# A change to a kernel

A Trainium2 kernel in raw Bass. Each change is traced through the code before it is run; then its result is given, and at the end why.

## The inputs

From the reference program:

~~~python
D_MODEL = 1024
BATCH = 1
SEQ = 256
DEPTH = 1
HEAD_DIM = 64
DILATED_GROUPS = ((128, 1), (512, 4), (2048, 16))
N_DIL = len(DILATED_GROUPS)
HEADS_PER_GROUP = 8
N_ATTN_HEADS = N_DIL * HEADS_PER_GROUP
ATTN_WIDTH = N_ATTN_HEADS * HEAD_DIM
ATTN_OUT_WIDTH = HEADS_PER_GROUP * HEAD_DIM
ATTN_BLOCK = 128
N_REL_BUCKETS = 32
REL_MAX_DISTANCE = 2048
D_INNER = 2 * D_MODEL
SSM_HEAD_DIM = 64
N_SSM_HEADS = D_INNER // SSM_HEAD_DIM
N_SSM_GROUPS = 4
HEADS_PER_SSM_GROUP = N_SSM_HEADS // N_SSM_GROUPS
D_STATE = 128
CONV_WIDTH = 4
SSD_CHUNK = 128
XBC_WIDTH = D_INNER + 2 * N_SSM_GROUPS * D_STATE
N_BRANCHES = 2
D_FF = -(-8 * D_MODEL // (3 * 256)) * 256
IN_PROJ_WIDTH = 3 * ATTN_WIDTH + D_INNER + XBC_WIDTH + N_SSM_HEADS + N_BRANCHES * D_MODEL
EPS = 1e-6
DEPTH_2 = 4
GRID_W = 64
CTX_LEN = 256
N_MIXERS = 3
D_FF_2 = 4 * D_MODEL
GLA_HEADS = 4
GLA_KEY_DIM = D_MODEL // 2
GLA_VAL_DIM = D_MODEL
GLA_DK = GLA_KEY_DIM // GLA_HEADS
GLA_DV = GLA_VAL_DIM // GLA_HEADS
def setup_inputs(seed=0):
    out = dict(first_inputs(seed))
    for name, value in second_inputs(seed + 1).items():
        if name != "x":
            out[name + "_2"] = value
    return out
def setup_inputs(seed=0):
    import zlib
    import numpy as np
    out = dict(_drawn_inputs(seed))
    spreads = {}
    factors = {'norm1_w': 2.782,
     'conv_b': 3.427,
     'ssm_norm_w': 4.72,
     'norm2_w': 3.795,
     'g_norm_mix_2': 5.091,
     'g_norm_mlp_2': 3.401,
     'gla_b_g_2': 4.261,
     'gla_g_head_2': 8.0,
     'conv_b_pw1_2': 43.289,
     'conv_b_dw_2': 37.326,
     'conv_ln_g_2': 43.538,
     'conv_ln_b_2': 178.795,
     'conv_b_pw2_2': 64.0,
     'attn_g_q_2': 28.379,
     'attn_g_k_2': 25.991,
     'd_skip': 2.9}
    for name, (base, spread) in spreads.items():
        noise = np.random.default_rng([zlib.crc32(name.encode()), seed]).standard_normal(out[name].shape)
        drawn = base * np.exp(spread * noise) if base else spread * noise
        out[name] = __import__('jax').numpy.asarray(drawn.astype(out[name].dtype))
    for name, factor in factors.items():
        out[name] = (out[name] * factor).astype(out[name].dtype)
    return out
~~~

## The kernel

This version passes the check below. Parts that the changes do not touch are left out, as marked.

~~~python
from contextlib import ExitStack
import numpy as np
import concourse.bass as bass
from concourse import mybir
F32 = mybir.dt.float32
F32R = mybir.dt.float32r
ALU = mybir.AluOpType
ACT = mybir.ActivationFunctionType
AX = mybir.AxisListType
P = 128
D = 1024
KC = D // P
S = 256
# ... lines 14 to 17 left out
RAW = 4
SPL = 2
MODU = 24
GAPM = 2
# ... lines 22 to 27 left out
HD = 64
GROUP_HEADS = 8
# ... lines 30 to 41 left out
FC = FF // P
XC = XBC // P
LAYERS = 4
FF2 = 4 * D
GH = 4
DV = 256
GCH = 64
TAPS = 31
# ... lines 50 to 53 left out
def layout(items):
    at, n = {}, 0
    for name, w in items:
        at[name] = (n, w)
        n += w
    return at, n
VEC, NVEC = layout([
    ("norm1", KC), ("norm2", KC), ("final", KC), ("conv_w", 4 * XC), ("conv_b", XC), ("dskip", DI // P),
# ... lines 62 to 68 stand in the diff
    c = np.zeros((P, NCST), np.float32)
    def put(name, a):
# ... lines 71 to 105 left out
    half = HD // 2
# ... lines 107 to 117 left out
        self.eng, self.sems, self.n = eng, sems, {}
    def value(self, key):
        return self.n.get(key, 0)
    def next(self, name, k=1, key=None):
        key = key or "w " + name
        self.n[key] = self.n.get(key, 0) + k
        return self.sems[name], self.value(key)
    def made(self, name, k=1):
        self.n["m " + name] = self.n.get("m " + name, 0) + k
        return self.sems[name], k
    def answered(self, made, taken):
        return self.sems[taken], self.value("m " + made)
    def own(self, name):
        return self.sems[name], self.value("m " + name)
# ... lines 132 to 138 stand in the diff
    "turned_taken", "values_ready",
    "y_gated", "gates_used", "dt_abs", "dt_log", "dta_ready", "sums_ready", "xs_turned", "xs_taken", "b_turned", "b_taken",
# ... lines 141 to 147 stand in the diff
def unit_plan():
    u = []
    def run(what, n):
        u.extend((what, k) for k in range(n))
# ... lines 152 to 211 left out
    if what in ("q", "k", "v"):
# ... lines 213 to 222 left out
def mod_first(layer, m):
    return 18 if m >= 18 else 0
def mod_last(layer, m):
    return m in (17, MODU - 1)
G1W = 48
def used(what):
    rows = {"attn_branch": 4, ("ffn_out", 2): FC - 2 * KC}.get(what, KC)
# ... lines 230 to 233 left out
def places(ring):
    split = [p for p, (what, k) in enumerate(ring) if not is_mod(what)]
    plain = [p for p, (what, k) in enumerate(ring) if is_mod(what)]
    at = {}
    for n, p in enumerate(split):
        what, k = ring[p]
# ... lines 240 to 248 left out
    b.vec = sb(ctx, "vec", [P, NVEC])
# ... lines 250 to 254 left out
    b.part = [sb(ctx, f"part{i}", [P, T2]) for i in range(4)]
    b.rstd = sb(ctx, "rstd", [P, T2])
    b.cond = sb(ctx, "cond", [P, KC, 32 + COND])
    b.modrow = sb(ctx, "modrow", [P, UC])
    b.mod = [sb(ctx, f"mod{i}", [P, 2 * MODC]) for i in range(2)]
    b.modg = [sb(ctx, f"modg{i}", [P, 2 * KC * 2]) for i in range(2)]
    b.sg = [sb(ctx, f"sg{i}", [P, T2]) for i in range(2)]
    b.small = sb(ctx, "small", [P, 64])
    with ExitStack() as one:
        b.xn1 = [sb(one, f"xn1{n}", [P, KC, S], F32R) for n in ("hi", "lo")]
# ... lines 265 to 304 left out
        b.go = sb(st, "go", [P, 4, DV])
# ... lines 306 to 324 left out
    b.bank = [ctx.enter_context(nc.psum_tensor(f"bank{i}", [P, 512], F32)) for i in range(8)]
# ... lines 326 to 334 left out
def turns_of_first():
    return sum(len(turned_groups(qt)) for _, qt in PAIRS)
# ... lines 337 to 339 left out
def chunks_of(n):
# ... lines 341 to 346 stand in the diff
    if n < 6:
        return b.sg[n - 4][:].rearrange("p (a t) -> p a t", t=S)
# ... lines 349 to 383 left out
def loads(nc, b, dram, R, sp):
# ... lines 385 to 388 left out
    sp.dma_start(b.vec[:, 0:KC], dram["vec"][:, 0:KC]).then_inc(R.sems["first_loaded"], 16)
    wall, ring = dram["wall"], dram["ring"]
    split, plain, at = places(ring)
# ... lines 392 to 396 left out
                sp.wait_ge(R.sems["mod_rows"], plain.index(before) + 1)
            else:
                sp.wait_ge(R.sems["lo_ready"], split.index(before) + 1)
# ... lines 400 to 404 left out
                sp.wait_ge(R.sems["chunk_taken"], 2 * at[("mlp_in", block[0][1] - 1), 0] + 2)
            if n >= 2:
                sp.wait_ge(R.sems["mod_multiplied"], n - 1)
# ... lines 408 to 410 left out
            sp.dma_start(b.vec[:, KC:NVEC], dram["vec"][:, KC:NVEC]).then_inc(R.sems["params_loaded"], 16)
# ... lines 412 to 422 left out
def products(nc, b, R, pe, ring):
    mm = nc.tensor.matmul
    g = {"chunks": 0, "unit": 0, "norms": 0, "mods": 0}
    split, plain, at = places(ring)
    bank = b.bank
    cst = lambda name: b.cst[:, CST[name][0]:CST[name][0] + CST[name][1]]
    ident, ones, tri = cst("ident"), cst("ones"), cst("tri")
    def three(out, w, x, first, last):
        (wh, wl), (xh, xl) = w, x
        mm(out, wh, xh, start=first, stop=False)
# ... lines 433 to 441 stand in the diff
                pe.wait_ge(*R.next("chunk_taken", both))
            out = bank[2 * s + c]
            if not tokens_out:
# ... lines 445 to 450 stand in the diff
                tiles = t // P // 2
                for a in range(tiles):
                    o = (c * tiles + a) * P
                    for k in range(kc):
                        last = three(out[:, a * UC:(a + 1) * UC], [h[:, k0 + k, o:o + P] for h in x],
                                     [w[s][:, k, :] for w in (b.whi, b.wlo)], k == 0, k == kc - 1)
            last.then_inc(*R.made("chunk_ready", both))
            g["chunks"] += both
            if between and c == 0:
                between()
        g["unit"] += 1
    def first_units(x, tokens, kc=KC, tail=4, single=False):
        columns = [(n, c) for n in range(2) for c in range(1 if single and not n else 2)]
        made = lambda n: 2 if single and not n else 1
# ... lines 465 to 491 left out
            pe.wait_ge(R.sems["chunk_taken"], g["chunks"] - 1)
# ... lines 493 to 501 left out
    def mods(layer, n, bank_of_sums, first):
        for _ in range(n):
            m = g["mods"]
            pos = plain[m]
            assert ring[pos] == (("mod", layer), m - plain_blocks(layer))
            w = b.raw[pos % RAW]
            if m == 0:
                pe.wait_ge(R.sems["cond_ready"], 1)
            place, size, groups = together(m)
            if m > plain_blocks(layer) + first:
                if place == 0:
                    mod_sums(m - 1, layer, bank_of_sums)
            elif m:
                pe.wait_ge(*R.next("mod_taken"))
            pe.wait_ge(R.sems[f"raw_loaded{pos % RAW}"], 16 * (pos // RAW + 1))
            for kk in range(KC):
                strip = 32 * (kk % 4)
                last = mm(bank_of_sums[strip:strip + 32, 0:UC], b.cond[:, kk, COND - 2 * place:COND - 2 * place + 32],
                          w[:, kk, :], start=(place == 0 and kk < 4), stop=(place == size - 1 and kk >= 4))
            last.then_inc(*R.made("mod_rows"))
            g["mods"] += 1
    def mod_sums(m, layer, bank_of_sums):
        place, size, groups = together(m)
        assert place == size - 1
        pe.wait_ge(R.sems["mod_rows_taken"], groups + 1)
        o = UC + 4 * (m - place - plain_blocks(layer))
        out = bank_of_sums[:, o:o + 4 * size].rearrange("p (m c s) -> p m c s", c=2, s=2)
        for c in range(2):
            last = mm(out[:, :, c, :], b.modrow[:, c * P:(c + 1) * P], cst("stripe")[:, 0:2 * size], start=True, stop=True)
        last.then_inc(*R.made("mod_ready"))
    def group_sums(n):
        done = R.value("m group_summed")
        pe.wait_ge(R.sems["mod_multiplied"], VGROUP * (done + 1))
        pe.wait_ge(R.sems["group_rows"], done // VGROUPS)
# ... lines 536 to 540 left out
    def group_turn():
        pe.wait_ge(*R.next("group_rows"))
        pe.wait_ge(*R.next("mod_taken"))
# ... lines 544 to 546 left out
        last.then_inc(*R.made("group_ready"))
    def stage(n, x, t, fresh=False, beside=None, between=None, ahead=0, **kw):
        for k in range(n):
            what, number = ring[split[g["unit"] - max(ahead - k, 0)]]
            if k >= ahead:
                unit(x, t, fresh=fresh and k == 0, between=between and (lambda: between(k)), **kw)
            if beside:
                beside(k)
# ... lines 555 to 562 stand in the diff
                group_sums(m // VSTEP - 1)
            if layer < LAYERS - 1 and m == VSPAN + 1:
                group_turn()
    def keep_on(n, out):
        for _ in range(n):
            mm(out[:, :], ones, cst("restart"), start=True, stop=True)
    def norm_sum(t, n=KC, within=None):
# ... lines 570 to 573 left out
        mm(bank[4][:, 0:t], ones, b.part[2][:, 0:t], start=True, stop=False)
        if within:
# ... lines 576 to 588 stand in the diff
    for gr in range(NG):
        last = mm(bank[(4, 6, 7)[gr]][0:GROUP_HEADS, 0:384], b.relb[:, gr * GROUP_HEADS:(gr + 1) * GROUP_HEADS],
                  b.rel[:, 0:384], start=True, stop=True)
    last.then_inc(*R.made("rel_rows"))
    stage(6, b.xn1, S)
    stage(6, b.xn1, S, tokens_out=True)
    pe.wait_ge(R.sems["chunk_taken"], 2 * at["z"])
    pe.wait_ge(R.sems["mod_taken"], 1)
    def beside(before):
        for k in range(8):
            s = g["unit"] % SPL
            pe.wait_ge(*R.next("lo_ready"))
# ... lines 601 to 614 left out
        for _ in range(n):
# ... lines 616 to 621 left out
        for odd, gr, o, col in PIECES:
# ... lines 623 to 631 left out
    def values(n):
# ... lines 633 to 635 left out
            pe.wait_ge(R.sems["part_ready"], KC + j)
        tiles = [(gr, kt) for gr in range(NG) for kt in range(qt + 1)]
        for i, (gr, kt) in enumerate(tiles):
            for odd in range(2):
                base, col = HD * odd, (gr * GROUP_HEADS + 2 * j + odd) * HD
# ... lines 641 to 683 left out
    stage(4, b.ao, S, kc=4, fresh=True)
    stage(12, b.xn1, S)
    stage(1, b.xn1, S, tokens_out=True)
    pe.wait_ge(R.sems["chunk_taken"], 2 * at["gates"])
# ... lines 688 to 736 left out
        last = mm(bank[6][:, ct * 64 + 32:ct * 64 + 64], ones, b.dt[:, 2, ct, :], start=True, stop=True)
    last.then_inc(*R.made("sums_ready"))
    for gr in range(SSM_G):
        last = nc.tensor.transpose(bank[7][:, gr * P:(gr + 1) * P], b.bc[:, gr, 0:P], ident)
# ... lines 741 to 770 left out
    stage(1, b.big, S, fresh=True)
    group_sum(3)
    stage(3, b.big, S)
    stage(4, b.big, S, k0=KC, fresh=True)
    stage(4, b.big, S, fresh=True)
# ... lines 776 to 778 left out
        stage(n, b.xn1, S, fresh=(p == 0))
        stage(4, b.big, S, kc=n, fresh=True)
# ... lines 781 to 793 left out
    def gla(i, t):
        last_layer = i == LAYERS - 1
        gate_bank, turn_bank, o_bank = bank[4], bank[5], bank[6:8]
# ... lines 797 to 829 left out
        pe.wait_ge(R.sems["chunk_taken"], 2 * at[("gla_qk", i // 3)])
        stage(2, b.xn, asked(i), beside=first_gates, ahead=1)
        stage(2, b.xn, T2)
        stage(4, b.xn, T2, tokens_out=True, beside=first_weights)
        for _ in slow_unit(b.xn, t):
            pass
        pe.wait_ge(R.sems["chunk_taken"], 2 * at[("gla_r", i // 3)])
# ... lines 837 to 891 left out
        pe.wait_ge(R.sems["chunk_taken"], 2 * at[("gla_out", i // 3)])
# ... lines 893 to 902 left out
            pe.wait_ge(R.sems["chunk_taken"], 2 * (at["pw1"] + k + 1))
# ... lines 904 to 925 left out
        stage(8, b.xn, T2, between=join_before, beside=depthwise_before, ahead=2)
# ... lines 927 to 942 left out
        for _ in first_units(b.xn, (T2, T2)):
# ... lines 944 to 1003 left out
                pe.wait_ge(R.sems["part_lo"], parts_before + j - 1)
# ... lines 1005 to 1013 left out
            pe.wait_ge(R.sems["chunk_taken"], 2 * at["att_v"])
# ... lines 1015 to 1017 left out
        stage(2, b.xn, T2, beside=heads_before, ahead=2)
        stage(3, b.xn, T2, beside=lambda k: heads_before(2 + k))
        stage(1, b.xn, T2, tokens_out=True, between=heads_and_scores)
# ... lines 1021 to 1031 left out
                pe.wait_ge(R.sems["chunk_taken"], 2 * at["att_out"])
# ... lines 1033 to 1040 left out
        stage(4, b.xn, T2, fresh=True)
# ... lines 1042 to 1074 left out
def splits_and_functions(nc, b, R, act, ring):
    fn = nc.scalar.activation
    g = {"unit": 0, "taken": 0, "part": 0}
    blocks, plain, at = places(ring)
    bank = b.bank
    def tables():
        nc.scalar.preload_act_table_set("natural_log_exp_and_others")
    def split():
        u = g["unit"]
        pos = blocks[u]
        act.wait_ge(R.sems[f"raw_loaded{pos % RAW}"], 16 * (pos // RAW + 1))
        if u >= SPL:
            act.wait_ge(*R.next("chunk_ready", 2, "hl_free"))
        rows, cols = used(ring[pos][0])
        nc.scalar.copy(b.whi[u % SPL][:, rows, cols], b.raw[pos % RAW][:, rows, cols]).then_inc(*R.made("hi_ready"))
        g["unit"] += 1
    def split_half(half):
        u = g["unit"]
        pos = blocks[u]
# ... lines 1094 to 1100 stand in the diff
    def part(dst, src=None, width=None, by_chunk=None):
        if by_chunk is None:
            act.wait_ge(*R.next("part_ready"))
        else:
            act.wait_ge(R.sems["chunk_taken"], by_chunk)
        src = b.part[g["part"] % 4][:, 0:width] if src is None else src
        nc.scalar.copy(dst, src).then_inc(*R.made("part_hi"))
        g["part"] += 1
    def chunk():
        act.wait_ge(*R.next("chunk_ready", 1, "evac"))
    def room():
        act.wait_ge(R.sems["chunk_taken"], R.value("evac") + (-2))
    def stage(n, body=None, last=False, ahead=False, skip=-1, made=0):
        for k in range(n):
            if not (last and k == n - 1) and not (ahead and k == (1 if n > 1 else -1)) and k != skip and k >= made:
                split()
            if body is None:
                R.n["evac"] = R.n.get("evac", 0) + 2
            else:
                body(k)
            g["taken"] += 1
# ... lines 1122 to 1127 left out
    def taken_squares(t, half=True, tabled=False):
# ... lines 1129 to 1135 left out
                act.wait_ge(R.sems["chunk_taken"], R.value("evac"))
                square(2 * k + c, b.x[:, 2 * k + c, 0:t], t)
        return body
    def rstd(t, width, ahead=True):
# ... lines 1140 to 1143 left out
    def rstd_of(t, width):
        act.wait_ge(*R.next("sum_ready"))
        fn(b.rstd[:, 0:t], bank[4][:, 0:t], ACT.Ln, bias=b.small[:, 63:64], scale=1.0 / width) \
            .then_inc(*R.made("stat_read"))
        act.wait_ge(*R.own("stat_read"))
        fn(b.rstd[:, 0:t], b.rstd[:, 0:t], ACT.Exp, scale=-0.5).then_inc(*R.made("rstd_ready"))
# ... lines 1150 to 1163 stand in the diff
    fn(b.small[:, 0:16], b.vec[:, cv:cv + 16], ACT.Sigmoid).then_inc(*R.made("gate_ready"))
    stage(18)
    def z_column(c):
        chunk()
        nc.scalar.copy(b.z[:, 2 * (g["taken"] - at["z"]) + c, :], bank[2 + c][:, 0:S]).then_inc(*R.made("fill_taken"))
    def copy_normaliser():
        act.wait_ge(*R.next("norm_ready"))
        nc.scalar.copy(b.sg[0][:, 0:S], bank[5][:, S:T2]).then_inc(*R.made("norm_copied"))
    tables()
    for n, (j, qt) in enumerate(PAIRS):
# ... lines 1174 to 1176 left out
        for odd in range(2):
            col = 2 * (n % 2) + odd
# ... lines 1179 to 1221 left out
    fn(ab, ab, ACT.Exp, scale=-1.0).then_inc(*R.made("act_step"))
    act.wait_ge(*R.own("act_step"))
    fn(ab, ab, ACT.Ln, bias=1.0).then_inc(*R.made("dt_log"))
# ... lines 1225 to 1251 left out
        fn(r, r, ACT.Exp, scale=-0.5).then_inc(*R.made("rstd_ready"))
# ... lines 1253 to 1302 left out
    stage(8, branches, made=2)
    for c in range(6, KC):
        part(b.big[0][:, c, :], width=S)
    stage(4, taken_squares(S, half=False))
    tables()
    rstd(S, D, ahead=False)
# ... lines 1309 to 1317 left out
        fn(dst, src, ACT.Ln, bias=bias, scale=1.0 / D).then_inc(*R.made(taken))
        act.wait_ge(*R.own(taken))
        return fn(dst, dst, ACT.Exp, scale=-0.5)
# ... lines 1321 to 1326 left out
            act.wait_ge(R.sems["chunk_taken"], R.value("evac"))
# ... lines 1328 to 1375 left out
    def gla(i, t):
        last_layer = i == LAYERS - 1
# ... lines 1378 to 1385 left out
        def decays(h, d):
# ... lines 1387 to 1391 left out
            fn(z, z, ACT.Exp, scale=1.0 / 16).then_inc(*R.made("kd_exp"))
        def turned(h, d):
            act.wait_ge(*R.next("kdt_ready"))
            nc.scalar.copy(turned_keys(b, h, d), bank[5][:].rearrange("p (a t) -> p a t", t=P)) \
                .then_inc(*R.made("kdt_taken"))
        def output_norm(h, half):
            act.wait_ge(*R.next("o_ready"))
            at = 4 * h + 2 * half
            for tt in range(2):
                fn(b.modrow[:], bank[6 + half][:, tt * DV:(tt + 1) * DV], ACT.Square,
                   accum_out=b.small[:, at + tt:at + tt + 1]).then_inc(*R.made("act_step"))
                act.wait_ge(*R.own("act_step"))
            fn(b.small[:, 16 + at:18 + at], b.small[:, at:at + 2], ACT.Ln, bias=b.small[:, 63:64], scale=1.0 / DV) \
# ... lines 1405 to 1411 stand in the diff
        def gated_parts(c, n, waits):
            for fc in range(c, c + n):
                act.wait_ge(*R.next("ot_taken", waits if fc == c else 1))
                nc.scalar.copy(b.xn[0][:, fc, 0:t], b.silu[:, fc, 0:t]).then_inc(*R.made("part_hi"))
# ... lines 1416 to 1426 left out
        stage(1, ahead=True)
        stage(4, beside_qk, skip=0)
# ... lines 1429 to 1433 left out
        for h in range(GH):
            ahead = h + 1 < GH
            tables()
            if h:
                output_norm(h - 1, 0)
# ... lines 1439 to 1447 stand in the diff
            if ahead:
                log_gate(h + 1, 1)
                decays(h + 1, 1)
# ... lines 1451 to 1457 stand in the diff
        output_norm(GH - 1, 0)
        gated_parts(6, 2, 1 if last_layer else 3)
        stage(4, taken_squares(t, half=not last_layer), ahead=True)
    def conv():
        def glu(k):
# ... lines 1463 to 1468 left out
            fn(b.sg[0][:], bank_of(1)[:], ACT.Sigmoid, bias=b.vec[:, bg:bg + 1]).then_inc(*R.made("gate_ready"))
# ... lines 1470 to 1479 left out
        stage(8, glu, ahead=True)
# ... lines 1481 to 1486 left out
        act.wait_ge(R.sems["part_lo"], R.value("m part_hi"))
# ... lines 1488 to 1497 left out
                act.wait_ge(R.sems["part_lo"], R.value("m part_hi") + (-3))
# ... lines 1499 to 1504 left out
        stage(4, taken_squares(T2, tabled=True), ahead=True)
    def attention():
# ... lines 1507 to 1520 left out
                act.wait_ge(R.sems["chunk_taken"], R.value("evac"))
                fn(b.part[n][:], b.aqk[:, c, :], ACT.Square).then_inc(*R.made("head_squares"))
        def exponent(n):
# ... lines 1524 to 1528 left out
            for odd in range(2):
                col = 2 * (n % 2) + odd
# ... lines 1531 to 1536 left out
        stage(2, head_squares, ahead=True)
# ... lines 1538 to 1561 left out
        rstd(t, D, ahead=paired(i, 1))
# ... lines 1563 to 1574 left out
def halves_and_mixes(nc, b, R, pool, ring, dram):
    tt = nc.gpsimd.tensor_tensor
    g = {"part": 0}
    split, plain, at = places(ring)
    def part(hi, lo, src=None, width=None):
# ... lines 1580 to 1583 left out
    def sum_squares(t, n=KC):
        total = b.part[2][:, 0:t]
        for c in range(1, n - 1):
            pool.wait_ge(*R.next("square_ready", 2 if c == 1 else 1))
# ... lines 1588 to 1591 left out
        R.next("square_ready")
    def parts_elsewhere(n):
        R.next("part_hi", n)
        g["part"] += n
# ... lines 1596 to 1602 stand in the diff
    pool.dma_start(tab, b.reltab[:]).then_inc(R.sems["rel_stored"], 16)
# ... lines 1604 to 1640 left out
            pool.wait_ge(R.sems["chunk_taken"], 2 * at[("gla_g1", i // 3)])
# ... lines 1642 to 1645 left out
            pool.wait_ge(R.sems["part_lo"], g["part"])
# ... lines 1647 to 1661 left out
            pool.wait_ge(R.sems["chunk_taken"], 2 * at["att_k"] + 2)
# ... lines 1663 to 1672 left out
def vectors(nc, b, R, dve, ring):
    ttn, sct, stt, cp = nc.vector.tensor_tensor, nc.vector.tensor_scalar, nc.vector.scalar_tensor_tensor, \
        nc.vector.tensor_copy
    g = {"unit": 0, "taken": 0, "part": 0, "rows": 0}
    blocks, plain, at = places(ring)
    bank = b.bank
    def vec(name, c=0, w=1):
        o = VEC[name][0]
        if isinstance(c, int):
            return b.vec[:, o + c:o + c + w]
        return b.vec[:, bass.ds(c + o, w)]
# ... lines 1684 to 1689 left out
    def step(ins):
        ins.then_inc(*R.made("dve_step"))
        dve.wait_ge(*R.own("dve_step"))
    def split():
        u = g["unit"]
        dve.wait_ge(*R.next("hi_ready"))
        rows, cols = used(ring[blocks[u]][0])
# ... lines 1697 to 1703 stand in the diff
        ins = ttn(b.wlo[u % SPL][:, rows, :], b.raw[blocks[u] % RAW][:, rows, :], b.whi[u % SPL][:, rows, :],
# ... lines 1705 to 1710 stand in the diff
            dve.wait_ge(*R.next("part_lo"))
        g["part"] += 1
        return b.part[(g["part"] - 1) % 4][:, 0:width]
    def in_place():
        R.n["w part_lo"] += 1
        g["part"] += 1
    def chunk():
        dve.wait_ge(*R.next("chunk_ready"))
    def bank_of(c):
        return bank[2 * (g["taken"] % SPL) + c]
    def stage(n, body, last=False, ahead=False, made=0):
        for k in range(n):
            if not (last and k == n - 1) and not (ahead and k == 0) and k >= made:
                split()
            what, number = ring[blocks[g["taken"]]]
            body(k)
            g["taken"] += 1
            beside = mod_beside(what, number)
            if beside:
# ... lines 1730 to 1738 stand in the diff
        if m:
            dve.wait_ge(R.sems["mod_ready"], m)
        cp(b.modrow[:], bank_of_rows[:, 0:UC]).then_inc(*R.made("mod_rows_taken"))
        g["rows"] += 1
    def take_mods(layer, k, n, sums):
        dve.wait_ge(R.sems["mod_ready"], together(plain_blocks(layer) + k + n - 1)[2] + 1)
        put_mods(layer, k, n, sums[:, UC + 4 * k:UC + 4 * (k + n)])
    def put_mods(layer, k, n, sums):
        m = b.mod[layer % 2][:].rearrange("p (m s) -> p m s", s=2)
        ttn(m[:, 2 * k:2 * (k + n), :], sums.rearrange("p (m s) -> p m s", s=2),
            vec("b_mod", layer * MODC + 2 * k, 2 * n).unsqueeze(2).to_broadcast([P, 2 * n, 2]), ALU.add) \
            .then_inc(*R.made("mod_taken"))
# ... lines 1751 to 1758 left out
    def multiply(layer, m):
        m -= VFIRST
        for op in range(8 * VMOD * m // VSPAN, 8 * VMOD * (m + 1) // VSPAN) if 0 <= m < VSPAN else ():
            n = R.value("m mod_multiplied")
            block, kc, s = op // 8, op % 8 // 2, op % 2
# ... lines 1764 to 1768 left out
                    dve.wait_ge(R.sems["group_summed"], n // VGROUP - 1)
# ... lines 1770 to 1773 left out
            if block % 2 == 0 and kc == 0:
                ins = sct(acc, w, c, None, ALU.mult)
            else:
                ins = stt(acc, w, c, acc, ALU.mult, ALU.add)
# ... lines 1778 to 1784 left out
    def take_to(buf, t, off=0, reverse=False, scale=None):
        def body(k):
            for c in range(2):
# ... lines 1788 to 1792 left out
                if scale is None:
                    cp(dst, src).then_inc(*R.made("chunk_taken"))
                else:
                    sct(dst, src, scale, None, ALU.mult).then_inc(*R.made("chunk_taken"))
        return body
# ... lines 1798 to 1805 stand in the diff
            else:
                stt(dst[:, c, 0:S], b.x[:, c, 0:S], vec(name, c), b.rstd[:, 0:S], ALU.mult, ALU.mult) \
                    .then_inc(*R.made("norm_input"))
    step(nc.vector.memset(b.small[:], EPS))
# ... lines 1810 to 1815 stand in the diff
    dve.wait_ge(*R.next("gate_ready"))
    ttn(b.cond[:, :, COND:COND + 2], vec("c", 0, 16).rearrange("p (k s) -> p k s", s=2),
        b.small[:, 0:16].rearrange("p (k s) -> p k s", s=2), ALU.mult).then_inc(*R.made("cond_ready"))
# ... lines 1819 to 1831 left out
    def front(n):
        j, qt = PAIRS[n]
        nk, o, col = P * (qt + 1), P - P * qt, 2 * (n % 2)
# ... lines 1835 to 1851 left out
    def pair(c):
# ... lines 1853 to 1858 left out
    for n, (j, qt) in enumerate(PAIRS):
        col = 2 * (n % 2)
# ... lines 1861 to 1886 left out
    def conv4(k):
        for tap in range(3):
            for c in range(2):
# ... lines 1890 to 1897 left out
                ins = stt(b.cacc[n][:], b.cin[n][:, tap:tap + S], vec("conv_w", ch * 4 + tap), b.cacc[n][:],
# ... lines 1899 to 2088 left out
    def norm_mod(i, which, t):
# ... lines 2090 to 2107 left out
        for c in range(KC):
            p = part(t)
            for s, o in streams(t):
                sc = 2 * (which * KC + c) + s
                scale = scales[:, c:c + 1] if i == 0 and which == 0 and s == 0 else b.modg[i % 2][:, sc:sc + 1]
                last = stt(p[:, o:o + S], b.x[:, c, o:o + S], scale, b.rstd[:, o:o + S], ALU.mult, ALU.mult)
                if c == 0 and s == 0 and t > S:
                    last.then_inc(*R.made("stream_ready"))
            last.then_inc(*R.made("part_ready"))
            if c == 0:
                second_half(0)
# ... lines 2119 to 2133 stand in the diff
                chunk()
                for s, o in streams(t):
                    ch = 2 * k + c
                    last = stt(b.x[:, ch, o:o + S], bank_of(c)[:, o:o + S], mcol(i, v, ch, s),
# ... lines 2138 to 2142 left out
    def gla(i, t):
        last_layer = i == LAYERS - 1
        gi = i // 3
# ... lines 2146 to 2175 left out
        def take_weights(h, d):
            dve.wait_ge(*R.next("att_ready"))
            tiles = asked(i) // P
            ttn(b.att[h % 2][d][:, 0:tiles, :], bank[4][:, 0:tiles * GCH].rearrange("p (a t) -> p a t", t=GCH),
                cst("causal" if d == 0 else "anticausal").unsqueeze(1).to_broadcast([P, tiles, GCH]), ALU.mult) \
                .then_inc(*R.made("att_taken"))
        def update(h, s, d):
            n = [[4, 5, 6, 7, 0, 1, 2, 3], [7, 6, 5, 4, 3, 2, 1, 0]][d][s]
            dve.wait_ge(*R.next("s_ready"))
            new, old = b.gs2[d][(s + 1) % 2], b.gs2[d][s % 2]
            if s == 0:
                cp(new, bank[d][:, 0:DV]).then_inc(*R.made("s_taken"))
            else:
# ... lines 2189 to 2207 stand in the diff
            chunk()
            dve.wait_ge(*R.next("gate_ready"))
# ... lines 2210 to 2212 left out
        def qk(k):
            for c in range(2):
                chunk()
                ch = 2 * k + c
                scale, t = ((D // 2 // GH) ** -0.5, asked(i)) if k < 2 else (1.0, T2)
                sct(b.gqk[:, ch, 0:t], bank_of(c)[:, 0:t], scale, None, ALU.mult).then_inc(*R.made("chunk_taken"))
# ... lines 2219 to 2239 left out
        for h in range(GH):
            ahead = h + 1 < GH
            for s in range(8):
                if s < 7:
                    for d in range(2):
                        update(h, s, d)
# ... lines 2246 to 2253 stand in the diff
                    if ahead:
                        sum_gates(h + 1, 0)
                elif s == 2:
# ... lines 2257 to 2259 left out
                        decay(h + 1, 0)
                elif s == 3:
# ... lines 2262 to 2272 stand in the diff
                    elif not last_layer:
                        gate_output(h, 0, S, S, bank[5])
                elif s == 6:
                    if ahead:
                        decay(h + 1, 1)
                    elif not last_layer:
                        gate_output(h, 1, S, S, bank[4])
# ... lines 2280 to 2290 stand in the diff
    def conv(i):
        for c in range(KC):
            for o in (0, PADT + S):
                nc.vector.memset(b.u[:, c, :, o:o + PADT], 0.0).then_inc(*R.made("dve_step"))
        dve.wait_ge(*R.own("dve_step"))
# ... lines 2296 to 2304 left out
        def taps(k):
            dve.wait_ge(*R.next("dw_based"))
            acc = b.dw[:, k, :].rearrange("p (s t) -> p s t", s=2)
            for tap in range(4 * TAP_GROUPS[k], TAPS):
                ins = stt(acc, b.u[:, k, :, tap:tap + S], vec("dw_w", k * TAPS + tap), acc, ALU.mult, ALU.add)
# ... lines 2310 to 2350 left out
    def attention(i):
# ... lines 2352 to 2375 left out
        def maxima(n):
            nk = T2 if PAIR_STEPS[n][1] < 2 else S
            dve.wait_ge(*R.next("scores_ready", 2))
            col = 2 * (n % 2)
# ... lines 2380 to 2395 left out
        def pair(j):
# ... lines 2397 to 2447 left out
def program(nc, x, vec, cst, rel, relb, wall, wg2, rope, out):
# ... lines 2449 to 2452 left out
    with ExitStack() as ctx:
# ... lines 2454 to 2457 left out
        def _(sp):
            loads(nc, b, dram, Role(nc.sync, sems), sp)
        @block.tensor
        def _(pe):
            products(nc, b, Role(nc.tensor, sems), pe, ring)
        @block.scalar
        def _(act):
            splits_and_functions(nc, b, Role(nc.scalar, sems), act, ring)
        @block.gpsimd
        def _(pool):
            halves_and_mixes(nc, b, Role(nc.gpsimd, sems), pool, ring, dram)
        @block.vector
        def _(dve):
            vectors(nc, b, Role(nc.vector, sems), dve, ring)
def lay_out(a):
    def feat(v):
        return np.ascontiguousarray(v.reshape(-1, P).T)
    def rows(v):
        return np.broadcast_to(v.reshape(1, -1), (P, v.size))
# ... lines 2477 to 2479 left out
    cols = {
        "norm1": feat(a["norm1_w"]), "norm2": feat(a["norm2_w"]), "final": feat(a["final_norm_w"]),
        "conv_w": taps(a["conv_w"][0]), "conv_b": feat(a["conv_b"]),
        "dskip": feat(np.repeat(a["d_skip"][0], HD)), "ssm_norm": feat(a["ssm_norm_w"]),
        "b_mod": feat(a["b_mod_2"]), "g_mix": feat(a["g_norm_mix_2"]), "g_mlp": feat(a["g_norm_mlp_2"]),
        "gla_b": feat(a["gla_b_g_2"]), "pw1_b": feat(a["conv_b_pw1_2"]), "dw_w": taps(a["conv_w_dw_2"][0]),
        "dw_b": feat(a["conv_b_dw_2"]), "ln_g": feat(a["conv_ln_g_2"]), "ln_b": feat(a["conv_ln_b_2"]),
# ... lines 2487 to 2493 stand in the diff
        r, c = w.shape
        u = np.zeros((P, KC, UC), np.float32)
        u[:, :r // P, :c] = w.reshape(r // P, P, c).transpose(1, 0, 2)
        return u.reshape(P, UW)
# ... lines 2498 to 2594 left out
~~~

## The check

Each version is built for the chip and then run in the instruction-level simulator with its race detector on. The run must end, and the outputs must be finite and agree with the reference within bounds. A version can fail by a data race, a semaphore race, a deadlock, NaN or inf, wrong values, a read of memory that it has not written, or a refusal by the build. The simulator fills memory that was never written with NaN and refuses most reads of bytes that still belong to an earlier tile. The race detector takes semaphore waits and drains, with what follows from them, as order. Queue order serves between TensorE's matmuls and transposes, except in the row-tile case below; on another engine it does not order a compute instruction's write after an earlier compute instruction's read, whatever the distance. It also counts as data races, when nothing orders them, two engines on one PSUM bank and 32-partition quadrant, reads included; two matmuls from different row tiles of one tiling mode into one bank and quadrant; and two Pool instructions in which different Q7 cores both read or both write the same 16 partitions, the cores being counted from each operand's start partition. A wait on an engine's compute instruction covers its earlier compute instructions. Most reads of SBUF or PSUM bytes last written under another tensor's name are refused, padding included.

## Change 1, to the kernel above

~~~diff
--- before.py
+++ after.py
@@ -62,7 +62,7 @@
     ("ssm_norm", DI // P), ("b_mod", LAYERS * MODC), ("g_mix", LAYERS * KC), ("g_mlp", LAYERS * KC),
     ("gla_b", 2 * 2 * GH), ("pw1_b", 2 * KC), ("dw_w", KC * TAPS), ("dw_b", KC), ("ln_g", KC), ("ln_b", KC),
     ("pw2_b", KC), ("g_q", 1), ("g_k", 1), ("c", 2 * KC), ("dt_b", SSM_HEADS), ("a_log", SSM_HEADS),
-    ("g_head", 2 * DV)])
+    ("g_head", 2 * DV // P)])
 CST, NCST = layout([("ident", P), ("ones", P), ("tri", P), ("blocks", P), ("causal", GCH), ("anticausal", GCH),
                     ("restart", T2), ("stripe", 32), ("heads", 4 * VGROUPS), ("one_row", 31 + VGROUPS)])
 def constants():
@@ -132,7 +132,7 @@
 SEMS = (["raw_loaded%d" % i for i in range(RAW)] + [
     "ctx_square", "ctx_summed", "ctx_sum_ready", "final_square", "weighted_square", "both_summed", "final_inverse", "first_loaded", "params_loaded", "tables_loaded", "x_loaded", "ctx_loaded", "first_summed", "rel_table", "rel_stored", "rel_loaded0", "rel_loaded1", "wg2_loaded",
     "rope_loaded", "keys_swapped", "result_ready", "stored",
-    "cond_ready", "mod_ready", "mod_taken", "mod_rows", "mod_rows_taken", "vmod_loaded0", "vmod_loaded1", "mod_multiplied", "group_summed", "group_rows", "group_ready", "half_ready", "stream_ready", "stream_hi", "hi_ready", "lo_ready", "chunk_ready", "chunk_taken", "part_ready", "part_hi", "part_lo",
+    "cond_ready", "mod_ready", "mod_taken", "mod_rows", "mod_rows_taken", "vmod_loaded0", "vmod_loaded1", "mod_multiplied", "group_summed", "group_rows", "group_ready", "half_ready", "own_square", "low_half", "stream_ready", "stream_hi", "hi_ready", "lo_ready", "chunk_ready", "chunk_taken", "part_ready", "part_hi", "part_lo",
     "dve_step", "act_step", "norm_input", "square_ready", "square_summed", "sum_ready", "stat_read", "rstd_ready",
     "gate_ready", "rel_rows", "cin_ready", "conv_ready", "xbc_ready",
     "scores_ready", "piece_ready", "fill_taken", "z_sig", "z_gated", "logits_taken", "neg_max", "exp_ready", "recip_ready", "probs_ready", "turned_ready",
@@ -141,7 +141,7 @@
     "toend_in", "toend_exp", "toend_ready", "state_ready", "state_taken", "cb_ready", "cb_taken",
     "spread_ready", "gap_ready", "decay_ready", "spread_exp", "mix_ready", "y_ready", "y_taken",
     "zg_ready", "z_ready", "zlog_ready", "cum_ready", "expb_ready", "gaps_ready", "kd_exp", "kd_ready",
-    "kdt_ready", "kdt_taken", "att_ready", "att_taken", "s_ready", "s_taken", "o_ready", "o_taken", "osq_ready",
+    "kdt_ready", "kdt_taken", "att_ready", "att_taken", "s_ready", "s_taken", "o_ready", "o_taken",
     "ot_ready", "ot_taken", "tapw_ready", "strips_ready", "strips_taken", "strips_joined",
     "dw_based", "dw_ready", "mean_summed", "mean_ready", "mean_taken", "centred", "ln_ready",
     "norm_ready", "norm_copied", "head_squares", "heads_summed", "qstat_read", "qn_ready", "rot_ready", "rot_taken"])
@@ -341,6 +341,8 @@
     return [j for j in range(2 * KC) if parts_by(n - 1) < 4 * (j + 1) <= parts_by(n)]
 def square_of(b, c):
     return b.part[(0, 1, 3)[c % 3]][:]
+def half_of(pair, n):
+    return pair[n // 2][:, (n % 2) * S:(n % 2 + 1) * S]
 def gates_of(b, n):
     if n < 4:
         return b.x[:, 2 * n:2 * n + 2, S:T2]
@@ -433,9 +435,12 @@
         mm(out, wh, xl, start=False, stop=False)
         return mm(out, wl, xh, start=False, stop=last)
     def unit(x, t, kc=KC, k0=0, tokens_out=False, fresh=False, single=False,
-             between=None):
+             between=None, halves=False):
         s = g["unit"] % SPL
-        pe.wait_ge(*R.next("lo_ready"))
+        if halves:
+            pe.wait_ge(R.sems["low_half"], 1)
+        else:
+            pe.wait_ge(*R.next("lo_ready"))
         for c in range(1 if single else 2):
             both = 2 if single else 1
             if g["chunks"] >= 4:
@@ -445,6 +450,8 @@
                 for k in range(kc):
                     if fresh and c == 0:
                         pe.wait_ge(*R.next("part_lo"))
+                    if halves and c == 0 and k == kc // 2:
+                        pe.wait_ge(*R.next("lo_ready"))
                     last = three(out[:, 0:t], [w[s][:, k, c * P:(c + 1) * P] for w in (b.whi, b.wlo)],
                                  [h[:, k0 + k, 0:t] for h in x], k == 0, k == kc - 1)
             else:
@@ -555,8 +562,10 @@
             mod = mod_beside(what, number)
             if mod:
                 mods(mod[0], 1, bank[5], mod_first(*mod))
-                if mod_last(*mod):
+                if mod_last(*mod) and what != "xbc":
                     mod_sums(plain_blocks(mod[0]) + mod[1], mod[0], bank[5])
+            if (what, number) == ("xbc", 6):
+                mod_sums(MODU - 1, 0, bank[5])
             layer, m = mlp_unit(what, number)
             m -= VFIRST
             if layer < LAYERS - 1 and m >= VSTEP and m % VSTEP == 0:
@@ -576,13 +585,23 @@
             within()
         pe.wait_ge(*R.next("square_ready", n))
         mm(bank[4][:, 0:t], ones, b.part[(n - 1) % 2][:, 0:t], start=False, stop=True).then_inc(*R.made("sum_ready"))
+    pe.wait_ge(R.sems["dve_step"], 3)
+    zeros = b.cond[:].rearrange("p k s -> p (k s)")
+    for _ in range(8):
+        mm(bank[7][:, 0:S], zeros[:, 0:P], zeros[:, 0:S], start=True, stop=True)
     pe.wait_ge(R.sems["first_loaded"], 32)
-    for c in range(KC):
+    for c in range(KC // 2):
         pe.wait_ge(*R.next("square_ready"))
-        mm(bank[4][:, 0:S], ones, b.part[c % 4][:, 0:S], start=(c == 0), stop=(c == KC - 1)) \
-            .then_inc(*R.made("first_summed" if c < KC - 1 else "sum_ready"))
+        mm(bank[4][:, 0:S], ones, b.part[c][:, 0:S], start=(c == 0), stop=False)
+        pe.wait_ge(R.sems["own_square"], c + 1)
+        last = mm(bank[4][:, 0:S], ones, half_of(b.sg, c), start=False, stop=(c == KC // 2 - 1))
+    last.then_inc(*R.made("sum_ready"))
     g["norms"] += 1
-    stage(6, b.xn1, S, fresh=True)
+    for _ in range(9):
+        mm(bank[7][:, 0:S], zeros[:, 0:P], zeros[:, 0:S], start=True, stop=True)
+    unit(b.xn1, S, fresh=True, halves=True)
+    mods(0, 1, bank[5], mod_first(0, 0))
+    stage(5, b.xn1, S)
     pe.wait_ge(R.sems["params_loaded"], 48)
     pe.wait_ge(R.sems["tables_loaded"], 32)
     pe.wait_ge(R.sems["stat_read"], 1)
@@ -1094,7 +1113,8 @@
         rows = slice(half * KC // 2, (half + 1) * KC // 2)
         if half == 0:
             act.wait_ge(R.sems[f"raw_loaded{pos % RAW}"], 16 * (pos // RAW + 1))
-            act.wait_ge(*R.next("chunk_ready", 2, "hl_free"))
+            if u >= SPL:
+                act.wait_ge(*R.next("chunk_ready", 2, "hl_free"))
         nc.scalar.copy(b.whi[u % SPL][:, rows, :], b.raw[pos % RAW][:, rows, :]) \
             .then_inc(*R.made("hi_ready" if half else "half_ready"))
         g["unit"] += half
@@ -1150,14 +1170,13 @@
     tables()
     act.wait_ge(R.sems["dve_step"], 2)
     act.wait_ge(R.sems["x_loaded"], 16)
+    for c in range(KC // 2):
+        fn(b.part[c][:, 0:S], b.x[:, c, 0:S], ACT.Square).then_inc(*R.made("square_ready"))
+    rstd_of(S, D)
+    split_half(0)
     for c in range(KC):
-        if c >= 4:
-            act.wait_ge(*R.next("first_summed"))
-        fn(b.part[c % 4][:, 0:S], b.x[:, c, 0:S], ACT.Square).then_inc(*R.made("square_ready"))
-    R.next("first_summed", 3)
-    rstd_of(S, D)
-    split()
-    for c in range(KC):
+        if c == 2:
+            split_half(1)
         part(b.xn1[0][:, c, :], width=S)
     act.wait_ge(R.sems["params_loaded"], 48)
     cv = VEC["c"][0]
@@ -1405,7 +1424,12 @@
                 .then_inc(*R.made("act_step"))
             act.wait_ge(*R.own("act_step"))
             fn(b.small[:, 32 + at:34 + at], b.small[:, 16 + at:18 + at], ACT.Exp, scale=-0.5) \
-                .then_inc(*R.made("osq_ready"))
+                .then_inc(*R.made("act_step"))
+            act.wait_ge(*R.own("act_step"))
+            for tt in range(2):
+                last = fn(b.go[:, 2 * half + tt, :], bank[6 + half][:, tt * DV:(tt + 1) * DV], ACT.Identity,
+                          scale=b.small[:, 32 + at + tt:33 + at + tt])
+            last.then_inc(*R.made("o_taken"))
         def output_gate(k, c):
             chunk()
             fn(b.silu[:, 2 * k + c, 0:t], bank[2 + c][:, 0:t], ACT.Sigmoid).then_inc(*R.made("gate_ready"))
@@ -1439,9 +1463,12 @@
             if ahead:
                 log_gate(h + 1, 0)
                 decays(h + 1, 0)
+                split_half(0)
+                split_half(1)
                 turned(h + 1, 0)
             else:
-                split()
+                split_half(0)
+                split_half(1)
                 gated_parts(0, 4, 1)
             if not last_layer:
                 output_norm(h, 1)
@@ -1451,7 +1478,6 @@
                 output_gate(h + 1, 0)
                 turned(h + 1, 1)
                 output_gate(h + 1, 1)
-                split()
                 g["taken"] += 1
             else:
                 gated_parts(4, 2, 1)
@@ -1596,7 +1622,7 @@
     def parts(n, pair, t):
         for c in range(n):
             part(pair[0][:, c, 0:t], pair[1][:, c, 0:t], width=t)
-    R.next("square_ready", KC)
+    R.next("square_ready", KC // 2)
     parts(KC, b.xn1, S)
     pool.wait_ge(R.sems["rel_table"], 1)
     tab = dram["reltab"]
@@ -1697,7 +1723,7 @@
         ttn(b.wlo[u % SPL][:, rows, cols], b.raw[blocks[u] % RAW][:, rows, cols], b.whi[u % SPL][:, rows, cols],
             ALU.subtract).then_inc(*R.made("lo_ready"))
         g["unit"] += 1
-    def split_half(half):
+    def split_half(half, told=None):
         u = g["unit"]
         rows = slice(half * KC // 2, (half + 1) * KC // 2)
         dve.wait_ge(*R.next("hi_ready" if half else "half_ready"))
@@ -1705,6 +1731,8 @@
                   ALU.subtract)
         if half:
             ins.then_inc(*R.made("lo_ready"))
+        elif told:
+            ins.then_inc(*R.made(told))
         g["unit"] += half
     def part(width):
         if g["part"] >= 4:
@@ -1730,9 +1758,11 @@
                 place, size, groups = together(plain_blocks(beside[0]) + beside[1])
                 if place == size - 1:
                     take_rows(bank[5])
-                if mod_last(*beside):
+                if mod_last(*beside) and what != "xbc":
                     m = mod_first(*beside)
                     take_mods(beside[0], m, beside[1] + 1 - m, bank[5])
+            if (what, number) == ("xbc", 6):
+                take_mods(0, mod_first(0, MODU - 1), MODU - mod_first(0, MODU - 1), bank[5])
     def take_rows(bank_of_rows):
         m = g["rows"]
         dve.wait_ge(R.sems["mod_rows"], GROUP_ENDS[m])
@@ -1798,8 +1828,8 @@
     def norm1(name, dst=None):
         dve.wait_ge(*R.next("rstd_ready"))
         for c in range(KC):
-            if name == "norm1" and c == 4:
-                split()
+            if name == "norm1" and c in (2, 4):
+                split_half(c // 4, "low_half")
             if dst is None:
                 stt(part(S), b.x[:, c, 0:S], vec(name, c), b.rstd[:, 0:S], ALU.mult, ALU.mult) \
                     .then_inc(*R.made("part_ready"))
@@ -1810,6 +1840,9 @@
     step(nc.vector.memset(b.small[:, 61:62], EPS * EPS))
     step(nc.vector.memset(b.cond[:], 0.0))
     dve.wait_ge(R.sems["x_loaded"], 16)
+    for c in range(KC // 2):
+        chunk_of_x = b.x[:, KC // 2 + c, 0:S]
+        ttn(half_of(b.sg, c), chunk_of_x, chunk_of_x, ALU.mult).then_inc(*R.made("own_square"))
     dve.wait_ge(R.sems["first_loaded"], 32)
     norm1("norm1")
     dve.wait_ge(R.sems["params_loaded"], 48)
@@ -2119,15 +2152,15 @@
             elif c > 1:
                 second_half(c - 1)
         second_half(KC - 1)
+        if ahead:
+            take_rows(bank[5])
+            take_mods(i + 1, which * GAPM, GAPM, bank[5])
         if i == 0 and which == 0:
             dve.wait_ge(R.sems["final_inverse"], 1)
             for c in range(KC):
                 stt(b.x[:, c, 0:S], b.x[:, c, 0:S], vec("final", c), b.sg[0][:, 0:S], ALU.mult, ALU.mult) \
                     .then_inc(*R.made("norm_input"))
             dve.wait_ge(*R.own("norm_input"))
-        if ahead:
-            take_rows(bank[5])
-            take_mods(i + 1, which * GAPM, GAPM, bank[5])
     def add_gated(i, v, t, beside=None):
         def body(k):
             for c in range(2):
@@ -2189,19 +2222,12 @@
                 dve.wait_ge(R.sems["s_taken"], R.n["m s_taken"] - 1)
                 stt(new, old, b.ends[h % 2][d][:, n:n + 1], bank[d][:, 0:DV], ALU.mult, ALU.add) \
                     .then_inc(*R.made("s_taken"))
-        gh = VEC["g_head"][0] + gi * DV
-        def scale_output(h, half):
-            dve.wait_ge(*R.next("osq_ready"))
-            for tt in (2 * half, 2 * half + 1):
-                col = 32 + 4 * h + tt
-                last = stt(b.go[:, tt, :], bank[6 + half][:, (tt % 2) * DV:(tt % 2 + 1) * DV],
-                           b.small[:, col:col + 1], b.vec[:, gh:gh + DV], ALU.mult, ALU.mult)
-            last.then_inc(*R.made("o_taken"))
         def gate_output(h, c, o, n, turn_bank):
             dve.wait_ge(*R.next("ot_ready"))
             dve.wait_ge(*R.own("chunk_taken"))
             r = b.silu[:, 2 * h + c, o:o + n]
-            ttn(r, turn_bank[:, o:o + n], r, ALU.mult).then_inc(*R.made("ot_taken"))
+            stt(r, turn_bank[:, o:o + n], vec("g_head", gi * DV // P + c), r, ALU.mult, ALU.mult) \
+                .then_inc(*R.made("ot_taken"))
             if o == 0:
                 in_place()
         def take_gate(k, c):
@@ -2246,8 +2272,6 @@
                 if s == 0:
                     if ahead:
                         log_gate(h + 1, 0)
-                    if h:
-                        scale_output(h - 1, 0)
                 elif s == 1:
                     if h:
                         gate_output(h - 1, 0, 0, t, bank[5])
@@ -2262,11 +2286,11 @@
                     if ahead:
                         take_weights(h + 1, 0)
                     take_gate(h, 1)
+                    split_half(0)
                 elif s == 4:
                     if ahead:
                         log_gate(h + 1, 1)
-                    if not last_layer:
-                        scale_output(h, 1)
+                    split_half(1)
                 elif s == 5:
                     if ahead:
                         sum_gates(h + 1, 1)
@@ -2280,11 +2304,7 @@
                 elif ahead:
                     take_gate(h + 1, 0)
                     take_weights(h + 1, 1)
-                    split()
                     g["taken"] += 1
-                else:
-                    split()
-        scale_output(GH - 1, 0)
         for c in range(2):
             gate_output(GH - 1, c, 0, S, bank[5 - c])
         stage(4, add_gated(i, 2, t), ahead=True)
@@ -2487,7 +2507,7 @@
         "pw2_b": feat(a["conv_b_pw2_2"]), "g_q": np.tile(a["attn_g_q_2"][0], 2)[:, None],
         "g_k": np.tile(a["attn_g_k_2"][0], 2)[:, None],
         "c": np.stack([feat(a["c_2"]), feat(a["c_ctx_2"])], axis=2).reshape(P, -1),
-        "dt_b": rows(a["dt_bias"]), "a_log": rows(a["a_log"]), "g_head": rows(a["gla_g_head_2"]),
+        "dt_b": rows(a["dt_bias"]), "a_log": rows(a["a_log"]), "g_head": feat(a["gla_g_head_2"]),
     }
     vec = np.concatenate([cols[n] for n in VEC], axis=1)
     def unit(w):
~~~

### Trace

1. Hunks in order.
- `g_head` shrinks from 512 to 4 columns of `b.vec`.
- `SEMS` gains `own_square` and `low_half`, and loses `osq_ready`.
- `half_of` gives 256-column halves of `b.sg`.
- `unit` gains `halves`, waiting on `low_half` and then on `lo_ready` at k = 4.
- PE and DVE move the last of the layer 0 mod sums from their `mod_last` unit to xbc 6, in bank 5.
- The PE head adds 8 and then 9 matmuls from `b.cond` into bank 7. The square sums use `b.part` and `b.sg` into bank 4, and the first unit is called by hand.
- The ACT head makes four squares and splits in halves. The `hl_free` wait becomes conditional.
- ACT `output_norm` writes `b.go` itself and signals `o_taken`. The GLA splits become halves placed earlier.
- Pool skips 4 squares instead of 8.
- DVE gets `told`, half splits in `norm1`, four own squares, `take_rows` moved before the final norm, `scale_output` removed, and `g_head` folded into `gate_output`.
- The host uses `feat` for `g_head`.

2. The square sum. ACT writes `b.part[0..3]` from x chunks 0 to 3 and increments `square_ready` to 4. DVE writes x chunks 4 to 7 squared: c=0 to `sg[0][:,0:256]`, c=1 to `sg[0][:,256:512]`, c=2 and 3 to `sg[1]`, with `own_square` at 1 to 4. PE at c=0 waits 1 and 1, with `start=True` once. At c=3 it waits 4 and 4, with `stop` on the second matmul. All eight chunks enter, and `sum_ready` is on the last. DVE rewrites `b.part` only after `rstd_ready`, which follows `sum_ready`, so those reads are covered. Pool's skip of 4 matches.

3. Half splits at the head. ACT issues `split_half(0)` with u=0: no `chunk_ready` wait, `half_ready` 1. It then copies parts 0 and 1, and issues `split_half(1)`, `hi_ready` 1. DVE makes parts 0 and 1 before c=2, waits `half_ready`, and signals `low_half` 1. It makes parts 2 and 3, then at c=4 runs `split_half(4 // 4)`, which waits `hi_ready` and signals `lo_ready`. ACT needs only two `part_ready` before `hi_ready`, so there is no cycle. PE waits `low_half` before rows 0 to 3 and `lo_ready` at k == 4, with `kc // 2` = 4. The row ranges agree.

4. Are the zeros defined? `pe.wait_ge(R.sems["dve_step"], 3)`: the steps are `small[:]`, `small[:, 61:62]`, `cond[:]`, so 3 covers the memset of `b.cond`. The flattened tensor has 8·(32+COND) columns, at least 256. The operands are fp32 in SBUF and the output is `bank[7][:, 0:256]`, within a bank. The later bank 7 writer at the head is PE again (`rel_rows`), in queue order. Reading initialised bytes holds.

5. Who next writes `b.cond`? DVE does: `ttn(b.cond[:, :, COND:COND + 2], ...)`, after `gate_ready`. The dummies read `zeros[:, 0:S]`, flattened columns 0 to 255, which include row k=0's columns COND and COND+1. COND's value is left out; `COND - 2 * place` with groups of a few blocks, and one fp32 stationary slice of 32, indicate a few tens, and an escape would need COND of about 256. So the bytes overlap.
- The first 8 matmuls stand before the matmul that increments `sum_ready`. ACT waits it in `rstd_of`, DVE waits `rstd_ready`, and so those reads precede the write.
- The 9 later matmuls stand after `last.then_inc(*R.made("sum_ready"))`. They carry no increment. The next PE increment is `chunk_ready` at the end of the first column chunk of `unit`.

6. Does anything before the DVE write wait on that `chunk_ready`?
- DVE: x loaded, own squares, `first_loaded`, `rstd_ready`, the `half_ready` and `hi_ready` waits, `part_lo` for parts 4 to 7, `params_loaded`, `gate_ready`. None is a PE signal after `sum_ready`.
- ACT up to `gate_ready`: `dve_step`, `x_loaded`, `sum_ready`, its own `stat_read`, `raw_loaded0`, eight `part_ready`, `params_loaded`. The only possible PE wait is `hl_free`, now under `if u >= SPL`, and u is 0.
- Pool: `part_lo` comes from parts; its body is partly left out, but it is paced by `part_hi`. A wait there on a chunk that itself waits for `part_lo` of all eight parts would be circular.
- SP: `params_loaded` could wait on `lo_ready`, a DVE signal. A wait on `mod_rows` needs `cond_ready`, and so cannot precede it.
Hence no edge runs from the 9 reads to the DVE write. `cond_ready` orders the write before later PE reads in `mods`, the opposite direction.

7. Is time enough to hide this? On the clock the nine matmuls probably finish first, since DVE has eight `stt` and a split to do. Between two engines the check takes only waits and drains, with what follows from them, as order. TensorE and VectorE are separate queues, and the Trainium skill's architecture overview says engines run in parallel and synchronise only through semaphores. A read of SBUF by PE against a later write by DVE is then unordered on every schedule.

8. Remaining places. `g_head`: `feat` of 2×256 gives [128, 4], and column `gi * 2 + c` matches feature c·128+p of the head. The scale is now per partition after the turn, and commutes with the per-token scale. `b.small` columns are written by ACT with `act_step` waits before use as scale, which guards the stale operand.

9. `b.go` now has ACT as writer. Its earlier PE readers are the turns, and the ordering from them to ACT runs through `o_ready`, whose PE lines (837 to 891) are left out; not judged. ACT reads banks 6 and 7, and signals `o_taken` on the later copy, which covers the earlier one. The early GLA splits wait on `hl_free` two units back; the exact PE order is left out. DVE `split_half(0)` and `(1)` at s = 3 and 4 follow ACT's two halves in order, and `wlo` reuse follows through `half_ready`.

10. The mod move: PE issues `mod_sums(MODU - 1, 0, bank[5])` and DVE `take_mods(0, 18, 6, bank[5])` both at xbc 6, with `mod_first(0, 23)` = 18, so the two sides agree. `take_rows` before the final norm only changes DVE order; `final_inverse` is not shown to depend on it.

11. Weighing. The forecast is a data race at the head: nine matmuls read `b.cond` after the `sum_ready` increment, and DVE writes the conditioning columns with no wait covering them. It is met before any GLA question and holds on every schedule. The residual doubt is the unseen COND and Pool's left-out lines.

Verdict before the run: it fails with a data race (chance of passing: 17 in 100).

### Result

The version failed with a data race.

~~~text
RaceCondition: Single-core race (core 0)
WRITE(cond) without proper synchronization with prior op READ(cond) which is PE instruction #25, but this WRITE is only synchronized with PE instructions through #16.
Prior Instruction I-852 :  PE Matmult out=[dt.float32@bank7_set:[[512, 128], [1, 256]]] in=[dt.float32@cond_set:[[336, 128], [1, 256]], dt.float32@cond_set:[[336, 128], [1, 128]]] start_tensor_calc=True stop_tensor_calc=True tile_size=(128, 128) tile_position=(0, 0) 
Current Instruction I-22997 : DVE TensorTensor wait:S[gate_ready]>=1 out=[dt.float32@cond_set+10:[[336, 128], [42, 8], [1, 2]]] in=[dt.float32@vec_set+746:[[830, 128], [1, 16]], dt.float32@small_set:[[64, 128], [1, 16]]] op=AluOpType.mult  update:S[cond_ready]++1
~~~

## Trying a fix

Steps 5 and 6 found this fault. PE instructions #17 to #25 are the nine matmuls after `sum_ready`; #16 is the last square-sum matmul. READ(cond) is #25, and WRITE(cond) is DVE's `ttn`, offset 10 being `COND`. A completion signal from #25 is missing.

~~~diff
--- before.py
+++ after.py
@@ -599,5 +599,6 @@
     g["norms"] += 1
     for _ in range(9):
-        mm(bank[7][:, 0:S], zeros[:, 0:P], zeros[:, 0:S], start=True, stop=True)
+        last = mm(bank[7][:, 0:S], zeros[:, 0:P], zeros[:, 0:S], start=True, stop=True)
+    last.then_inc(*R.made("first_summed"))
     unit(b.xn1, S, fresh=True, halves=True)
     mods(0, 1, bank[5], mod_first(0, 0))
@@ -1848,4 +1849,5 @@
     dve.wait_ge(R.sems["params_loaded"], 48)
     dve.wait_ge(*R.next("gate_ready"))
+    dve.wait_ge(*R.next("first_summed"))
     ttn(b.cond[:, :, COND:COND + 2], vec("c", 0, 16).rearrange("p (k s) -> p k s", s=2),
         b.small[:, 0:16].rearrange("p (k s) -> p k s", s=2), ALU.mult).then_inc(*R.made("cond_ready"))
~~~

The ninth matmul now increments `first_summed`, idle in the printed lines after the change, and DVE waits for 1 before writing `b.cond`. That covers all seventeen zero matmuls. The nine wait on nothing DVE does later, so no cycle arises. The main risk is a second race hidden in the GLA part, where ACT now writes `b.go`, or in the moved mod sums; their PE lines are partly left out. Chance of passing: 69 in 100.

The patched version failed with a data race.

~~~text
RaceCondition: Single-core race (core 0)
WRITE(part0) without proper synchronization with prior op READ(part0) which is PE instruction #9103, but this WRITE is only synchronized with PE instructions through #9100.
Prior Instruction I-10904 :  PE Matmult wait:S[square_ready]>=37 out=[dt.float32@bank4_set:[[512, 128], [1, 512]]] in=[dt.float32@part0_set:[[512, 128], [1, 512]], dt.float32@cst_set+128:[[1240, 128], [1, 128]]] start_tensor_calc=True stop_tensor_calc=False tile_size=(128, 128) tile_position=(0, 0)  update:S[first_summed]++1
Current Instruction I-20772 : ACT Activation wait:S[first_summed]>=1 out=[dt.float32@part0_set:[[512, 128], [1, 512]]] in=[dt.float32@dw_set+2048:[[4096, 128], [1, 512]], 0, 1, 0] func=ActivationFunctionType.Square  update:S[square_ready]++1
~~~

### A second try, on top of the first

The race on `b.cond` is no longer reported, so its cause stands; the first patch fell short in its choice of semaphore. The new message shows `first_summed` still in use in left-out lines: PE instruction #9103 reads `part0` and increments it, and ACT's squaring of `dw` waits for 1 before overwriting `part0`. The change removed the head's seven increments together with ACT's seven counted waits, so ACT's next wait asks for 1. The extra increment after the nine zero matmuls meets that count long before #9103, so the WRITE is ordered only through PE #9100. `R.made` on PE and `R.next` on ACT count separately, and nothing corrects the surplus. The head's signal needs a semaphore that nothing else increments or waits on. A new entry in `SEMS`, used by PE and DVE alone, supplies it and restores every later count of `first_summed`.

~~~diff
--- before.py
+++ after.py
@@ -132,5 +132,5 @@
 SEMS = (["raw_loaded%d" % i for i in range(RAW)] + [
     "ctx_square", "ctx_summed", "ctx_sum_ready", "final_square", "weighted_square", "both_summed", "final_inverse", "first_loaded", "params_loaded", "tables_loaded", "x_loaded", "ctx_loaded", "first_summed", "rel_table", "rel_stored", "rel_loaded0", "rel_loaded1", "wg2_loaded",
-    "rope_loaded", "keys_swapped", "result_ready", "stored",
+    "rope_loaded", "keys_swapped", "result_ready", "stored", "zeros_read",
     "cond_ready", "mod_ready", "mod_taken", "mod_rows", "mod_rows_taken", "vmod_loaded0", "vmod_loaded1", "mod_multiplied", "group_summed", "group_rows", "group_ready", "half_ready", "own_square", "low_half", "stream_ready", "stream_hi", "hi_ready", "lo_ready", "chunk_ready", "chunk_taken", "part_ready", "part_hi", "part_lo",
     "dve_step", "act_step", "norm_input", "square_ready", "square_summed", "sum_ready", "stat_read", "rstd_ready",
@@ -600,5 +600,5 @@
     for _ in range(9):
         last = mm(bank[7][:, 0:S], zeros[:, 0:P], zeros[:, 0:S], start=True, stop=True)
-    last.then_inc(*R.made("first_summed"))
+    last.then_inc(*R.made("zeros_read"))
     unit(b.xn1, S, fresh=True, halves=True)
     mods(0, 1, bank[5], mod_first(0, 0))
@@ -1849,5 +1849,5 @@
     dve.wait_ge(R.sems["params_loaded"], 48)
     dve.wait_ge(*R.next("gate_ready"))
-    dve.wait_ge(*R.next("first_summed"))
+    dve.wait_ge(*R.next("zeros_read"))
     ttn(b.cond[:, :, COND:COND + 2], vec("c", 0, 16).rearrange("p (k s) -> p k s", s=2),
         b.small[:, 0:16].rearrange("p (k s) -> p k s", s=2), ALU.mult).then_inc(*R.made("cond_ready"))
~~~

The head signal now has one increment and one wait, both for 1, so DVE's write still follows all nine reads, and `first_summed` counts again as the change left it. One more semaphore is allocated; the printed list stays under the 256 on the core, of which some are reserved. No wait cycle is added. What remains is a fault that the earlier stops may have hidden, in the GLA rewrite, the moved mod sums or the values, which have not yet been compared. Chance of passing: 82 in 100.

The patched version passed the check.

The run confirms that a semaphore of its own orders the nine reads before DVE's write and leaves `first_summed` as the change had it; nothing was run on a chip. This cures the race that the check reports, by the order that was missing. It gives up DVE's freedom to write `b.cond` while those matmuls still run. One count is wrong: "ACT's seven counted waits" were four waits, followed by `R.next("first_summed", 3)`. The first try's reuse of `first_summed` rested on left-out lines. The second try's "needs a semaphore that nothing else increments or waits on" is too strict: raising the later counts of `first_summed` by one could also have served, which was not run.

## Why change 1 failed

The deciding rule is the check's: waits and drains give order, elapsed time does not. Before the change PE read `b.cond` only behind `cond_ready`, which DVE's write itself increments, so no earlier read stood in the way of that write.

The first try broke a second rule. A wait for at least a count identifies one event only while no other increment can reach that count first. The increment added to `first_summed`, with ACT's later count not raised to match, released that wait too early.

On a chip (not run) the late write would still store the right conditioning. Only the dummy products could change, and the printed `rel_rows` matmuls overwrite their part of bank 7 with `start=True`. No printed line uses those products, so only the checker objects.

The trace in hindsight. The forecast was right, and steps 5 and 6 decided it.

Step 5 is false in one detail: COND is 10, not "a few tens"; the message gives offset 10 and a row of 42. Its overlap conclusion stands.

Step 6 partly rested on left-out Pool and SP lines; "only synchronized with PE instructions through #16" settles them. Step 7's "probably finish first" was a guess with no bearing on the verdict. Step 9 left `b.go` and the GLA splits open on omitted lines. The patched version keeps those lines, so the check finds no fault there.

To carry over. When filler matmuls are added to keep the PE busy, treat their operands as real reads: find the next writer of those bytes and check that a signal from the last filler instruction or a later compute instruction on its engine reaches it, or use constants that are never rewritten. Give such a signal a semaphore that no other wait counts, or raise the later counts on a shared one to match.
